# A change to a kernel

A Trainium2 kernel in raw Bass. Each change is traced through the code before it is run; then its result is given, and at the end why.

## The inputs

From the reference program:

~~~python
D_MODEL = 1024
BATCH = 1
SEQ = 256
DEPTH = 2
MEM_LEN = 256
EPS = 1e-6
SB_HEADS = 8
SB_HEAD_DIM = 64
SB_WIDTH = SB_HEADS * SB_HEAD_DIM
SB_BLOCK = 128
GLA_HEADS = 4
GLA_DK = 64
GLA_DV = 128
GLA_KW = GLA_HEADS * GLA_DK
GLA_VW = GLA_HEADS * GLA_DV
GLA_GATE_RANK = 16
GLA_GATE_TAU = 16.0
GLA_CHUNK = 64
CA_HEADS = 4
CA_HEAD_DIM = 128
CA_WIDTH = CA_HEADS * CA_HEAD_DIM
N_BRANCH = 3
IN_SPLITS = (SB_WIDTH, SB_WIDTH, SB_WIDTH, GLA_KW, GLA_KW, GLA_VW, GLA_GATE_RANK, GLA_VW, CA_WIDTH, N_BRANCH * D_MODEL)
IN_WIDTH = 3 * SB_WIDTH + 2 * GLA_KW + 2 * GLA_VW + GLA_GATE_RANK + CA_WIDTH + N_BRANCH * D_MODEL
D_FF = 2816
N_EXPERTS = 8
TOP_K = 2
D_FF_EXPERT = 3584
N_DENSE = (DEPTH + 1) // 2
N_MOE = DEPTH // 2
kernel_name = 'hybrid_sb_gla_memxattn_moe_trunk'
_drawn_inputs = setup_inputs
def setup_inputs(seed: int = 0) -> dict:
    key = jax.random.key(seed)
    ks = jax.random.split(key, 24)
    f32 = jnp.float32
    L = DEPTH
    def nrm(k, shape, fan_in):
        return jax.random.normal(k, shape, f32) * (fan_in ** -0.5)
    def gain(k, shape):
        return 1.0 + 0.1 * jax.random.normal(k, shape, f32)
    return {
        'x': jax.random.normal(ks[0], (BATCH, SEQ, D_MODEL), f32),
        'mem': jax.random.normal(ks[1], (BATCH, MEM_LEN, D_MODEL), f32),
        'mix_norm_g': gain(ks[2], (L, D_MODEL)),
        'w_in': nrm(ks[3], (L, D_MODEL, IN_WIDTH), D_MODEL),
        'sb_q_g': gain(ks[4], (L, SB_HEAD_DIM)),
        'sb_k_g': gain(ks[5], (L, SB_HEAD_DIM)),
        'gla_a_up': nrm(ks[6], (L, GLA_GATE_RANK, GLA_KW), GLA_GATE_RANK),
        'gla_a_b': 0.1 * jax.random.normal(ks[7], (L, GLA_KW), f32),
        'gla_o_g': gain(ks[8], (L, GLA_DV)),
        'ca_q_g': gain(ks[9], (L, CA_HEAD_DIM)),
        'ca_k_g': gain(ks[10], (L, CA_HEAD_DIM)),
        'mem_norm_g': gain(ks[11], (L, D_MODEL)),
        'w_mem_kv': nrm(ks[12], (L, D_MODEL, 2 * CA_WIDTH), D_MODEL),
        'w_br_sb': nrm(ks[13], (L, SB_WIDTH, D_MODEL), SB_WIDTH),
        'w_br_gla': nrm(ks[14], (L, GLA_VW, D_MODEL), GLA_VW),
        'w_br_ca': nrm(ks[15], (L, CA_WIDTH, D_MODEL), CA_WIDTH),
        'w_out': nrm(ks[16], (L, D_MODEL, D_MODEL), D_MODEL),
        'ffn_norm_g': gain(ks[17], (L, D_MODEL)),
        'ff_w_gate_up': nrm(ks[18], (N_DENSE, D_MODEL, 2 * D_FF), D_MODEL),
        'ff_w_down': nrm(ks[19], (N_DENSE, D_FF, D_MODEL), D_FF),
        'moe_w_router': nrm(ks[20], (N_MOE, D_MODEL, N_EXPERTS), D_MODEL),
        'moe_w_gate_up': nrm(ks[21], (N_MOE, N_EXPERTS, D_MODEL, 2 * D_FF_EXPERT), D_MODEL),
        'moe_w_down': nrm(ks[22], (N_MOE, N_EXPERTS, D_FF_EXPERT, D_MODEL), D_FF_EXPERT),
    }
def setup_inputs(seed=0):
    import zlib
    import numpy as np
    out = dict(_drawn_inputs(seed))
    spreads = {}
    factors = {'ca_q_g': 2.844}
    for name, (base, spread) in spreads.items():
        noise = np.random.default_rng([zlib.crc32(name.encode()), seed]).standard_normal(out[name].shape)
        drawn = base * np.exp(spread * noise) if base else spread * noise
        out[name] = __import__('jax').numpy.asarray(drawn.astype(out[name].dtype))
    for name, factor in factors.items():
        out[name] = (out[name] * factor).astype(out[name].dtype)
    return out
~~~

## The kernel

This version passes the check below. Parts that the changes do not touch are left out, as marked.

~~~python
from contextlib import ExitStack
import concourse.bass as bass
from concourse import mybir
F32 = mybir.dt.float32
F32R = mybir.dt.float32r
I32 = mybir.dt.int32
U32 = mybir.dt.uint32
ALU = mybir.AluOpType
ACT = mybir.ActivationFunctionType
AX = mybir.AxisListType
P = 128
SEQ, DM, MEM = 256, 1024, 256
# ... lines 13 to 16 left out
BW = 512
# ... lines 18 to 21 left out
D_FF, EXPERTS, D_EXP = 2816, 8, 3584
C_SBQ, C_SBK, C_SBV, C_GQK, C_GV = 0, BW, 2 * BW, 3 * BW, 4 * BW
C_GA = C_GV + GLA_HEADS * GLA_DV
C_GR = C_GA + GATE_RANK
C_CAQ = C_GR + GLA_HEADS * GLA_DV
# ... lines 27 to 33 stand in the diff
EXP_SLAB = 2048
EXP_RAW, LOAD = 21, 3
FIRST_RAW = EXP_RAW + 1
TRIPLES = (6, 0, 1, 2, 3, 4, 5)
PLACES = [LOAD * t + n for t in TRIPLES for n in range(LOAD)] + [EXP_RAW]
# ... lines 39 to 42 left out
STEP = [(c, min(DM, D_EXP - c)) for c in range(0, D_EXP, DM)]
STEPS = len(STEP)
GU = [KT * 2 * w // EXP_SLAB for _, w in STEP]
DN = [w // P * DM // EXP_SLAB for _, w in STEP]
EXP_SLABS = sum(GU) + sum(DN)
SINGLE_SLOTS = 2
SINGLE = SINGLE_SLOTS * EXP_SLABS
END = EXP_SLABS - 2 * LOAD
HT = DM // P
LANE, LANES = 32, 4
PAIR, HALVES = 2 * LANE, 2
# ... lines 54 to 59 stand in the diff
def column(n):
    return slice(n, n + 1) if type(n) is int else bass.ds(n, 1)
def is_first(i):
    return type(i) is int and i == 0
WIDE_BLOCKS, FEW_BLOCKS = 3, 2
CAP, FEW = WIDE_BLOCKS * LANE, FEW_BLOCKS * LANE
# ... lines 66 to 69 left out
SLOTS = EXPERTS + OVER
# ... lines 71 to 73 left out
class Product:
    def __init__(self, name, layer, kind, lhs, slabs, width, banks, taker):
# ... lines 76 to 84 left out
        self.set_groups(sizes, {i for i, k in enumerate(sizes) if k > 1})
# ... lines 86 to 88 left out
def product_table(w_in, w_mem_kv, w_br, w_out, ff_gu, ff_down):
# ... lines 90 to 94 left out
        p.before = [q for q in table if q.banks & banks][-3:]
# ... lines 96 to 100 left out
    def cols(name, layer, w, c, width, lhs, taker, pair=None):
# ... lines 102 to 110 left out
        add(name, layer, "cols", lhs, slabs, width, pairs[pair], taker)
# ... lines 112 to 114 left out
    for l in range(LAYERS):
        cols("mem_k", l, w_mem_kv[l], 0, BW, "xt0", "act")
        for name, c in (("sb_q", C_SBQ), ("sb_k", C_SBK), ("sb_v", C_SBV)):
            cols(name, l, w_in[l], c, BW, "xt1", "act")
        cols("mem_v", l, w_mem_kv[l], BW, BW, "xt0", "act")
        for name, c, width in (("gla_qk", C_GQK, BW), ("ca_q", C_CAQ, BW), ("gla_v", C_GV, BW),
                               ("gla_a", C_GA, GATE_RANK), ("gla_r", C_GR, BW)):
            cols(name, l, w_in[l], c, width, "xt1", "act")
        for b in range(BRANCHES):
            for h in range(2):
                cols(f"gate{h}", l, w_in[l], C_GATE + b * DM + h * BW, BW, "xt1", "act")
            rows(f"branch{b}", l, w_br[b][l], 0, 4, f"ot{b % 2}", four)
        rows("out", l, w_out[l], 0, KT, "xt0", four)
        if l == 0:
            for part in FF_PARTS:
                for c, width in part:
                    cols("ff_gate", l, ff_gu, c, width, "xt0", "act", 0)
                    cols("ff_up", l, ff_gu, D_FF + c, width, "xt0", "dve", 1)
# ... lines 133 to 135 left out
def trunk(nc, x_in, mem_in, mix_norm_g, w_in, sb_q_g, sb_k_g, gla_a_up, gla_a_b, gla_o_g, ca_q_g,
          ca_k_g, mem_norm_g, w_mem_kv, w_br_sb, w_br_gla, w_br_ca, w_out, ffn_norm_g, ff_gate_up,
          ff_down, moe_router, moe_slabs, out):
    table = product_table(w_in, w_mem_kv, (w_br_sb, w_br_gla, w_br_ca), w_out, ff_gate_up[0],
                          ff_down[0])
    flat = [s for p in table for s in p.slabs]
    PRE = len(flat)
# ... lines 143 to 145 left out
    with ExitStack() as ctx:
        def sb(name, shape, dt=F32):
            return ctx.enter_context(nc.sbuf_tensor(name, shape, dt))
        def sem(name):
            return ctx.enter_context(nc.semaphore(name))
# ... lines 151 to 155 left out
        half = sb("half", [P, 16])
# ... lines 157 to 195 left out
        exp_raw = sb("exp_raw", [P, EXP_RAW, EXP_SLAB])
        yf = sb("yf", [P, 2, WIDE_BLOCKS * OUT], F32R)
        hs = sb("hs", [P, WIDE_BLOCKS * STEP[0][1] // LANES])
# ... lines 199 to 207 left out
        exp_slots = [exp_raw[:, n, :] for n in range(EXP_RAW)] + [exp_extra[:, :]]
        route_x = exp_raw[:, 19, :].rearrange("p (t k c) -> p t k c", t=NT, k=KT)
# ... lines 210 to 255 left out
        before, excess, start_at = sm(464, E), sm(472, E), sm(480, E)
# ... lines 257 to 261 left out
        ps = ctx.enter_context(nc.psum_tensor("ps", [P, 4 * BW], F32))
        raw_ready = [sem(f"raw_ready{i}") for i in range(RAW)]
        hi_ready, lo_ready, slab_used = sem("hi_ready"), sem("lo_ready"), sem("slab_used")
        taken = {"act": sem("act_took"), "dve": sem("dve_took"), "rows": sem("tile_took")}
        tile_done, left_done = sem("tile_done"), sem("left_done")
        side_ready, side_free = sem("side_ready"), sem("side_free")
        first_tile = [sem("mem_tile0_loaded"), sem("mem_tile1_loaded")]
        mem_saved, mem_back = sem("mem_saved"), sem("mem_back")
        mem_rows_loaded = sem("mem_rows_loaded")
        mem_rows_turned, mem_gain_ready = sem("mem_rows_turned"), sem("mem_gain_ready")
        x_loaded, gain_loaded, gains_loaded = (sem(n) for n in (
            "x_loaded", "gain_loaded", "gains_loaded"))
        consts = sem("consts")
        norm_sq, norm_ms, norm_rs, norm_done = (sem(f"norm_{n}") for n in ("sq", "ms", "rs", "done"))
        turn_ready, turn_hi, turn_lo = sem("turn_ready"), sem("turn_hi"), sem("turn_lo")
        head_ms, head_rs, head_scaled, head_done = (sem(f"head_{n}") for n in (
            "ms", "rs", "scaled", "done"))
        sb_sp, sb_uu, sb_um, sb_min, sb_exp, sb_wm, sb_hi, sb_tri, sb_u_hi, sb_u_lo = (
            sem(f"sb_{n}") for n in ("softplus", "u", "u_masked", "arg", "weight", "weight_masked",
                                     "hi", "tri", "u_hi", "u_lo"))
        gla_lg, gla_la, gla_exp, gla_dec, gla_sc, gla_zero, gla_mask, gla_state, \
            gla_o, gla_scaled, gla_hi = (sem(f"gla_{n}") for n in (
                "lg", "la", "exp", "dec", "scores", "zero", "masked", "states", "o",
                "scaled", "hi"))
        ca_max, ca_exp, ca_scaled, ca_pt, ca_ptv, ca_hi = (sem(f"ca_{n}") for n in (
            "max", "exp", "scaled", "pT_act", "pT_dve", "hi"))
        branch_lo = sem("branch_lo")
        merge_step = sem("merge_step")
        ff_h, ff_hi, ff_lo = (sem(f"ff_{n}") for n in ("h", "hi", "lo"))
        act_step, dve_step, pool_step = sem("act_step"), sem("dve_step"), sem("pool_step")
        r_const, r_assign, r_gap, r_wd, r_table = (sem(f"route_{n}") for n in (
            "consts", "assigned", "gap", "weights", "table"))
        route_loaded, route_h, route_turned, route_act, route_dve, route_logit, route_pos, \
            route_count = (sem(f"route_{n}") for n in (
                "w_loaded", "h", "turned", "x_act", "x_dve", "logits", "positions", "counts"))
        sel_ready, route_sum, route_folded = sem("sel_ready"), sem("route_sum"), sem("route_folded")
        route_part, route_copied = sem("route_parts"), sem("route_copied")
        gathered, x_ready, pos_ready, selt_turned, selt_ready = (sem(n) for n in (
# ... lines 300 to 306 stand in the diff
        more_ready = [sem(f"more_ready{i}") for i in range(EXP_RAW // LOAD)]
        end_ready = [sem(f"end_ready{i}") for i in range(EXP_SLABS - END)]
        last_half_ready = sem("last_half_ready")
        def load_ready(i, j):
            rounds = EXP_SLABS // EXP_RAW
# ... lines 312 to 314 left out
            each = sum(n < END for n in range(j % EXP_RAW, EXP_SLABS, EXP_RAW))
            return i * (16 * each) + 16 * (known + j // EXP_RAW + 1 - each * len(BLOCKS_AT))
        def place(i, j):
            n = i * EXP_SLABS + j if type(i) is int else SINGLE
            return PLACES[(n + TURN) % FIRST_RAW if n < SINGLE else j % EXP_RAW]
# ... lines 320 to 325 stand in the diff
            elif j % LOAD == 0:
                pe.wait_ge(more_ready[j % EXP_RAW // LOAD], load_ready(i, j))
        def token_banks(i, blocks):
            return [range(b, min(b + (1 if is_first(i) else 2), blocks))
                    for b in range(0, blocks, 1 if is_first(i) else 2)]
        def token_column(i, b):
            if is_first(i):
                return (b + 1) * BW
            return DM + (BW if type(i) is int and i == 1 else 0) + b * OUT
        def banks_before(i):
            known = min(i, len(BLOCKS_AT)) if type(i) is int else len(BLOCKS_AT)
            return sum(len(token_banks(n, b)) for n, b in enumerate(BLOCKS_AT[:known])) + (i - known)
# ... lines 338 to 347 left out
        def hidden_rows(s, blocks, pairs):
            w = lanes_wide(s)
            if pairs:
                return hs[:, 0:blocks * w].rearrange("p (k b c) -> p b k c", b=blocks, c=LANE)
            return hs[:, 0:blocks * w].rearrange("p (b c) -> p b c", c=w)
        def paired(i):
            return not is_first(i)
        def half_rows(a, h):
            return a[h * PAIR:(h + 1) * PAIR]
        def lane(a, g):
            return a[g * LANE:(g + 1) * LANE]
        def raw_slot(j):
            return w_raw[:, j % RAW, :]
        def raw_columns(s):
            dst = raw_slot(s)[:, 0:sizes[s]]
            if len(flat[s].shape) == 3:
                return dst.rearrange("p (k n) -> p k n", k=flat[s].shape[1])
            return dst
# ... lines 366 to 413 left out
        def split_slabs(p, splits_until, side, take, edge):
            for g, group in enumerate(p.groups):
# ... lines 416 to 449 left out
        LEFT, RIGHT = slice(0, BW), slice(BW, DM)
        LEFT_K, RIGHT_K = slice(0, KT // 2), slice(KT // 2, KT)
        start_x = [a[:, :, :].rearrange("p t c -> p (t c)") for a in (tok, sq)]
        gain_columns = pa[:, 3 * BW:3 * BW + LAYERS * KT]
        def gain_halves(s):
            for p in table:
                if p.name in ("mem_k", "mem_v") and p.first <= s < p.end:
                    per = SLAB // p.width
                    k = p.layer * KT + (s - p.first) * per
                    return [(slice(n * p.width, (n + 1) * p.width), mem_gain[:, k + n:k + n + 1])
                            for n in range(per)]
            return []
        def turned_half(t, half):
            return ps[:, t * DM:(t + 1) * DM][:, half].rearrange("p (k t) -> p k t", t=P)
# ... lines 464 to 477 left out
        def hidden_tile(p):
            c = [q for q in table if q.name == "ff_up"].index(p)
            part = [x for x in FF_PARTS if FF_BLOCKS[c] in x][0]
            return (FF_BLOCKS[c][0] - part[0][0]) // P
# ... lines 482 to 487 stand in the diff
            last_gate = [p for p in table if p.name == "gate1"][-1]
            def after_last(*turn):
                return max(s + 1 for s in range(PRE - RAW, PRE) if s % RAW in turn)
            def first_slabs():
                for j in (21, 0, 1, 2, 3, 4, 20, 5, 6, 7, 17, 18, 8, 9, 10, 13, 11, 14, 12, 15, 16, 19):
# ... lines 493 to 498 left out
                    elif j == 20:
                        sp.wait_ge(slab_used, branch1.end)
                    elif j == 5:
                        sp.wait_ge(branch_lo, BRANCHES + 3)
                    elif j == 17:
                        sp.wait_ge(slab_used, last_gate.end)
# ... lines 505 to 510 left out
                    elif j == 13:
                        sp.wait_ge(slab_used, after_last(3, 4))
                    elif j == 11:
                        sp.wait_ge(lo_ready, after_last(4))
                        sp.wait_ge(slab_used, after_last(0))
                    elif j == 14:
                        sp.wait_ge(slab_used, after_last(0, 1))
                    elif j == 12:
                        sp.wait_ge(slab_used, after_last(1, 2))
                    elif j == 15:
                        sp.wait_ge(slab_used, after_last(2, 3))
                    elif j == 16:
                        sp.wait_ge(slab_used, after_last(4))
# ... lines 524 to 526 left out
                    n = (PLACES.index(j) - TURN) % FIRST_RAW
                    sp.dma_start(exp_slots[j], moe_slabs[0, n // LOAD, :, n % LOAD, :])\
                        .then_inc(first_ready[n], 16)
                    yield
            def single_slabs(e, i, js):
                for j in js:
                    sp.wait_ge(slab_used, i * EXP_SLABS + (PRE + j + 1 - FIRST_RAW))
# ... lines 534 to 539 stand in the diff
                    sp.wait_ge(slab_used, i * EXP_SLABS + (PRE + j + LOAD - EXP_RAW))
                    n, at = j % EXP_RAW, place(i, j)
                    sp.dma_start(exp_raw[:, at:at + LOAD, :].rearrange("p a n -> p (a n)"),
                                 moe_slabs[bass.ds(e, 1), j // LOAD]
                                 .rearrange("e p a n -> (e p) (a n)"))\
                        .then_inc(more_ready[n // LOAD], 16)
                for j in range(end, EXP_SLABS):
                    sp.wait_ge(slab_used, i * EXP_SLABS + (PRE + j + 1 - EXP_RAW))
                    src = moe_slabs[bass.ds(e, 1), j // LOAD, :, j % LOAD, :].rearrange("e p n -> (e p) n")
                    dst = exp_slots[place(i, j)]
                    if j < EXP_SLABS - 1:
                        sp.dma_start(dst, src).then_inc(end_ready[j - END], 16)
                        continue
                    sp.dma_start(dst[:, 0:DM], src[:, 0:DM]).then_inc(end_ready[j - END], 16)
# ... lines 554 to 560 stand in the diff
                    sp.dma_start(mem_turned[:, :], mem_parts).then_inc(mem_saved, 16)
                if s == last_down.first + RAW:
                    sp.wait_ge(slab_used, last_up.end)
                    sp.dma_start(mem_parts, mem_turned[:, :]).then_inc(mem_back, 16)
                if s == 8 * RAW:
                    sp.dma_start(route_w[:, :, :], moe_router[0].rearrange("(k p) n -> p k n", p=P))\
                        .then_inc(route_loaded, 16)
                    with nc.allow_non_contiguous_dma(reason="1024 numbers, once"):
# ... lines 569 to 575 stand in the diff
                sp.dma_start(raw_columns(s), src).then_inc(raw_ready[s % RAW], 16)
                for _ in range(EARLY.get(PRE - s, 0)):
                    next(first)
            for _ in first:
                pass
            single_slabs(0, 0, range(FIRST_RAW, EXP_SLABS))
# ... lines 582 to 588 stand in the diff
            with sp.Fori(len(BLOCKS_AT), slots) as i:
                e = sp.value_load(slot_i[0:1, bass.ds(i + 1, 1)], min_val=0, max_val=EXPERTS - 1)
                expert_slabs(e, i)
            for n in range(2 * NT):
                t, half = n // 2, (LEFT, RIGHT)[n % 2]
                sp.wait_ge(last_added, n + 1)
                sp.dma_start(result[:, t, half], xs[:, t, half]).then_inc(stored, 16)
            sp.wait_ge(stored, 2 * NT * 16)
        @block.gpsimd
        def _(pool):
# ... lines 599 to 610 left out
            def start():
                link(pool.memset(half[:, :], -0.5))
# ... lines 613 to 617 left out
                pool.wait_ge(raw_ready[1], 16)
                load_gain(0)
            def mixer_gains(l):
                for i, (g, n) in enumerate(((sb_q_g, SB_DH), (sb_k_g, SB_DH), (gla_o_g, GLA_DV),
# ... lines 622 to 648 left out
            def inverse_root(rstd=nrstd):
                nonlocal norms
                for t in range(NT):
                    norms += 1
                    pool.wait_ge(norm_ms, norms)
                    pool.tensor_tensor(rstd[:, t:t + 1], nms[:, t:t + 1], half[:, 0:1], ALU.pow)\
# ... lines 655 to 776 left out
            for n, r in enumerate(RANK_OF_SLOT):
# ... lines 778 to 784 left out
        def _(act):
# ... lines 786 to 791 left out
            def split(s):
                act.wait_ge(raw_ready[s % RAW], 16 * (s // RAW + 1))
                if s >= SPLIT:
                    act.wait_ge(slab_used, s - SPLIT + 1)
                n = sizes[s]
                dst, raw = w_hi[:, s % SPLIT, 0:n], raw_slot(s)[:, 0:n]
                for cols, scale in gain_halves(s):
                    if s == 0:
                        act.wait_ge(mem_gain_ready, 1)
                    ins = act.activation(dst[:, cols], raw[:, cols], ACT.Copy, scale=scale)
# ... lines 802 to 806 left out
                act.activation(dst, raw, ACT.Copy).then_inc(hi_ready, 1)
            done = 0
            def splits_until(n):
                nonlocal done
                while done < min(n, PRE):
# ... lines 812 to 829 left out
            def turned(dst, banks, t):
                nonlocal turns
                turns += 1
                act.wait_ge(turn_ready, turns)
                act.activation(dst[:, 0, :, t * P:(t + 1) * P],
                               banks[:, t * DM:(t + 1) * DM].rearrange("p (k t) -> p k t", k=KT),
                               ACT.Copy).then_inc(turn_hi, 1)
# ... lines 837 to 844 stand in the diff
                splits_until(2)
            def x_norm(l):
                if l == 0:
                    splits_until(3)
# ... lines 849 to 872 left out
            def route_left(t, turns):
                act.wait_ge(route_turned, turns)
                act.activation(route_x[:, t, LEFT_K, :], turned_half(t, LEFT), ACT.Copy)\
# ... lines 876 to 892 left out
            def bank(p, t):
# ... lines 894 to 897 left out
            def product(p, side, finish):
# ... lines 899 to 904 left out
                act.wait_ge(slab_used, p.end)
# ... lines 906 to 916 left out
                if p.name in NORMED:
                    for t in range(NT):
                        act.activation(tok[:, t, :], bank(p, t), ACT.Copy, scale=root(t))
                        ins = act.activation(sq[:, t, :], bank(p, t), ACT.Square, scale=root(t))
                    ins.then_inc(taken["act"], 1)
                    return
                if p.name == "gla_a":
                    at = min(p.banks) * BW
                    act.activation(gaT[0:2 * GATE_RANK, :], pa[0:2 * GATE_RANK, at:at + SEQ],
                                   ACT.Copy)\
                        .then_inc(taken["act"], 1)
                    return
                dst, func = {"mem_v": (cv, ACT.Copy), "sb_v": (sv, ACT.Copy),
                             "gla_qk": (gqk, ACT.Copy), "gla_v": (gv, ACT.Copy),
# ... lines 931 to 940 left out
                if func != ACT.Copy:
# ... lines 942 to 956 left out
            def sb_work(l):
                for c in range(SB_HEADS // 2):
                    k = 4 * l + c
                    exp_ln_table()
                    if k == 0:
                        act.wait_ge(consts, 2)
                        for n, a in enumerate((neg_tri, neg_one)):
                            act.activation(tri[:, n, :], a[:, :], ACT.Copy).then_inc(sb_tri, 1)
# ... lines 965 to 971 left out
                    act.activation(sb_parts[:, 0], sb_u, ACT.Copy).then_inc(sb_u_hi, 1)
# ... lines 973 to 981 left out
                    act.activation(ot[0][:, 0, c, :], ps[:, 0:SEQ], ACT.Copy).then_inc(sb_hi, 1)
                    yield
            def gla_work(l):
# ... lines 985 to 1003 left out
                for r in (0, GLA_CHUNK):
                    ins = act.activation(
                        scT[r:r + GLA_CHUNK, :, r:r + GLA_CHUNK],
                        ps[r:r + GLA_CHUNK, 2 * BW:4 * BW].rearrange("p (a i) -> p a i", a=8)
                        [:, :, r:r + GLA_CHUNK], ACT.Copy)
# ... lines 1009 to 1012 left out
                for par in range(2):
                    src = ps[:, par * BW:(par + 1) * BW].rearrange("p (b t d) -> p t b d", b=2, t=NT)
                    for dst, func in ((go, ACT.Copy), (sq[:, :, :], ACT.Square)):
# ... lines 1016 to 1023 left out
                for t in range(NT):
                    act.activation(ot[1][:, 0, :, t * P:(t + 1) * P],
                                   ps[:, t * BW:(t + 1) * BW].rearrange("p (h t) -> p h t", h=4),
                                   ACT.Copy, scale=head_gains[:, l, 2:3]).then_inc(gla_hi, 1)
                yield
            def ca_work(l):
# ... lines 1030 to 1045 left out
                act.activation(pT[:, 0, :, :].rearrange("p h t -> p (h t)"), ps[:, 0:2 * BW],
                               ACT.Copy).then_inc(ca_pt, 1)
# ... lines 1048 to 1050 left out
                act.activation(ot[0][:, 0, :, :].rearrange("p h t -> p (h t)"), ps[:, 0:2 * BW],
                               ACT.Copy).then_inc(ca_hi, 1)
                yield
            blocks = 0
            def ff_work(width, k0):
# ... lines 1056 to 1059 left out
                for t in range(NT):
                    act.activation(ht[:, 0, k0:k0 + n, t * P:(t + 1) * P],
                                   ps[:, t * BW:t * BW + width].rearrange("p (k t) -> p k t", k=n),
                                   ACT.Copy).then_inc(ff_hi, 1)
# ... lines 1064 to 1071 left out
            def route_copy(t):
                act.wait_ge(route_part, t + 1)
                act.activation(route_s[:, t, :], pa[:, t * DM:t * DM + P], ACT.Copy)\
# ... lines 1075 to 1082 left out
            def output(n, blocks):
                act.wait_ge(slab_used, n * EXP_SLABS + PRE)
                act.activation(yf[:, 0, 0:blocks * OUT], ps[:, 0:blocks * OUT], ACT.Copy)\
                    .then_inc(y_hi, 1)
            def expert(i, blocks, blocks_ago, blocks_next):
                used = i * EXP_SLABS + PRE
                if not is_first(i):
                    output(i, blocks_ago)
                for s in range(STEPS):
                    used += GU[s]
                    act.wait_ge(slab_used, used)
# ... lines 1094 to 1100 left out
            act.wait_ge(r_table, 1)
            slots = act.value_load(slot_i[0:1, 0:1], min_val=EXPERTS, max_val=SLOTS)
            for i in range(1, len(BLOCKS_AT)):
                expert(i, blocks_of(i), blocks_of(i - 1), blocks_of(i + 1))
# ... lines 1105 to 1113 stand in the diff
            def link(ins):
                nonlocal steps
                steps += 1
                ins.then_inc(dve_step, 1)
                dve.wait_ge(dve_step, steps)
            done = 0
            def splits_until(n):
                nonlocal done
                while done < min(n, PRE):
# ... lines 1123 to 1126 left out
                    for cols, scale in gain_halves(s):
                        ins = dve.scalar_tensor_tensor(out=dst[:, cols], in0=raw[:, cols],
                                                       scalar=scale, in1=hi[:, cols].bitcast(F32),
# ... lines 1130 to 1240 left out
            def take(p, t):
# ... lines 1242 to 1245 left out
                elif not last_out(p):
                    dve.wait_ge(slab_used, p.end)
                count = NT * (p.nth - 1) + t + 1
                if last_out(p) and t == NT - 1:
                    dve.wait_ge(left_done, 1)
                    dve.tensor_tensor(xs[:, t, LEFT], pa[:, t * DM:t * DM + BW],
                                      xs[:, t, LEFT], ALU.add).then_inc(route_sum, 1)
# ... lines 1253 to 1256 left out
                    dve.wait_ge(slab_used, p.end)
                    dve.tensor_tensor(xs[:, t, RIGHT], pa[:, t * DM + BW:(t + 1) * DM],
                                      xs[:, t, RIGHT], ALU.add).then_inc(route_sum, 1)
# ... lines 1260 to 1263 left out
                if p.name == "out" and t == NT - 1:
# ... lines 1265 to 1267 left out
                    dve.tensor_tensor(xs[:, t, RIGHT], pa[:, t * DM + BW:(t + 1) * DM],
                                      xs[:, t, RIGHT], ALU.add).then_inc(taken["rows"], 1)
# ... lines 1270 to 1289 left out
            def product(p, side, finish):
# ... lines 1291 to 1297 left out
                dve.wait_ge(slab_used, p.end)
# ... lines 1299 to 1382 left out
            def gla_work(l):
# ... lines 1384 to 1398 left out
                for t in range(NT):
                    v = ps[:, t * BW:(t + 1) * BW].rearrange("p (a b t) -> p a b t", a=2, b=2)
                    cols = slice(t * P, (t + 1) * P)
# ... lines 1402 to 1442 left out
                for t in range(NT):
                    cols = slice(t * P, (t + 1) * P)
# ... lines 1445 to 1489 left out
            def ff_work(width, k0):
# ... lines 1491 to 1494 left out
                for t in range(NT):
                    cols = slice(t * P, (t + 1) * P)
# ... lines 1497 to 1628 left out
            def choose(i, blocks):
                dve.wait_ge(selt_turned, i + 1)
                rows = [row_no[:, b:b + 1] for b in range(blocks)]
                for b, row in enumerate([pair_row] + rows[2:] if paired(i) else rows):
# ... lines 1633 to 1638 left out
            def output_lo(n, blocks):
                dve.wait_ge(y_hi, n)
                dve.tensor_tensor(yf[:, 1, 0:blocks * OUT], ps[:, 0:blocks * OUT],
                                  yf[:, 0, 0:blocks * OUT].bitcast(F32), ALU.subtract)\
                    .then_inc(y_ready, 1)
            def expert(i, blocks, blocks_ago, blocks_next):
                used = i * EXP_SLABS + PRE
                if not is_first(i):
                    output_lo(i, blocks_ago)
                for s in range(STEPS):
# ... lines 1649 to 1651 left out
                    dve.wait_ge(slab_used, used)
# ... lines 1653 to 1657 left out
                    dve.transpose(hf[:, s % 2, 0:n], hs[:, 0:n]).then_inc(e_turned, 1)
# ... lines 1659 to 1664 left out
            expert(0, blocks_of(0), 0, blocks_of(1))
            dve.wait_ge(r_table, 1)
            slots = dve.value_load(slot_i[0:1, 0:1], min_val=EXPERTS, max_val=SLOTS)
            for i in range(1, len(BLOCKS_AT)):
# ... lines 1669 to 1677 stand in the diff
                        .then_inc(last_added, 1)
        @block.tensor
        def _(pe):
            frees = 0
# ... lines 1682 to 1703 left out
            def idle_turns(n, bank):
                for _ in range(n):
                    pe.matmul(pa[:, bank * BW:bank * BW + P], ident[:, :], ident[:, :], start=True,
# ... lines 1707 to 1758 left out
            def idle_passes(n, bank):
                for _ in range(n):
                    pe.matmul(pa[:, bank * BW:(bank + 1) * BW], xt0[:, 0, 0, 0:P],
# ... lines 1762 to 1769 left out
            def product(p, side, finish):
# ... lines 1771 to 1850 left out
                def multiply_halves(group, t):
                    for c in range(2):
                        for i, n in enumerate(group):
# ... lines 1854 to 1859 left out
                            if c == 1:
                                ins.then_inc(slab_used, 1)
# ... lines 1862 to 1867 left out
                for g, group in enumerate(p.groups):
                    if g not in p.by_tile:
                        if p is table[0] and g < 2:
                            multiply_first(g).then_inc(slab_used, 1)
# ... lines 1872 to 1875 left out
                        multiply(group[0], range(NT)).then_inc(slab_used, 1)
                        side()
                        continue
                    for t in range(NT):
# ... lines 1880 to 1886 left out
                        for i, n in enumerate(group):
# ... lines 1888 to 1892 left out
                            if t == NT - 1:
                                ins.then_inc(slab_used, 1)
# ... lines 1895 to 1965 left out
            def gla_work(l):
# ... lines 1967 to 1995 left out
                for b in range(2):
                    for t in range(NT):
                        for h in range(2):
                            r = slice(h * GLA_DK, (h + 1) * GLA_DK)
                            cols = slice(t * P, (t + 1) * P)
# ... lines 2001 to 2122 left out
            def gather(n, blocks):
                ends = [part[-1] for part in token_banks(n, blocks)]
                for b in range(blocks):
                    at = token_column(n, b)
                    for t in range(NT):
                        if b == 0:
                            pe.wait_ge(sel_ready, n * NT + (t + 1))
                        for g in range(LANES):
                            ins = mm(lane(ps, g)[:, at:at + OUT],
                                     sel[:, t, b * LANE:(b + 1) * LANE],
                                     hn[:, t, g * OUT:(g + 1) * OUT],
# ... lines 2134 to 2137 left out
            def scatter_slot(n, blocks):
# ... lines 2139 to 2141 left out
                for t in range(NT):
                    for part in range(2 if pairs else 0):
                        for g in (0, 2, 1, 3):
                            c, n = g * BW + t * OUT, g % 2 * OUT
                            ins = mm(ps[:, c:c + OUT],
                                     half_rows(selT, g // 2)[:, 0, t * P:(t + 1) * P],
                                     half_rows(yf, g // 2)[:, part, n:n + OUT],
                                     part == 0 and t == 0, part == 1 and blocks == 2)
                    for part in range(2 if pairs and blocks > 2 else 0):
                        for g in range(LANES):
                            c = g * BW + t * OUT
                            ins = mm(ps[:, c:c + OUT], lane(selT, g)[:, 1, t * P:(t + 1) * P],
                                     lane(yf, g)[:, part, BW:BW + OUT], False, part == 1)
                    for b in range(0 if pairs else blocks):
                        for part in range(2):
                            for g in range(LANES):
                                c = g * BW + t * OUT
                                ins = mm(ps[:, c:c + OUT],
                                         lane(selT, g)[:, b, t * P:(t + 1) * P],
                                         lane(yf, g)[:, part, b * OUT:(b + 1) * OUT],
                                         b == 0 and part == 0 and t == 0,
# ... lines 2163 to 2177 stand in the diff
                pe.wait_ge(pos_ready, i + 1)
                for t in range(NT):
                    ins = mm(ps[:, DM + t * P:DM + (t + 1) * P],
                             pos_now[:, t:t + 1].broadcast_to([P, P]), ident[:, :], t == 0, True)
                ins.then_inc(selt_turned, 1)
            def expert(i, blocks, blocks_ago, blocks_next):
                j = 0
                def gate_and_up(s, part):
# ... lines 2186 to 2189 left out
                    for q in part:
                        wait_slab(pe, i, j)
                        for kk in range(n):
                            k = q * n + kk
                            for b in range(blocks):
                                for m, bank in enumerate(banks):
                                    if s == 0 and k == 0 and b == bank[0]:
                                        pe.wait_ge(x_ready, banks_before(i) + (m + 1))
                                for g in range(LANES):
                                    c = kk * LANES * w + g * w
                                    ins = mm(lane(pa, g)[:, b * BW:b * BW + w],
                                             xf[:, (b * KT + k) * LANE:(b * KT + k + 1) * LANE],
                                             exp_slots[place(i, j)][:, c:c + w],
                                             k == 0, k == KT - 1)
                        ins.then_inc(slab_used, 1)
                        j += 1
                def down(s, part):
# ... lines 2207 to 2212 left out
                    for qs in (part[a:a + each] for a in range(0, len(part), each)):
                        for m, q in enumerate(qs):
# ... lines 2215 to 2217 left out
                            for kk in range(n):
                                k = q * n + kk
                                if kk == 1 and j + m == EXP_SLABS - 1 and type(i) is not int:
                                    pe.wait_ge(last_half_ready, i * 16 + 16 * (1 - len(BLOCKS_AT)))
                                for h in range(HALVES):
                                    c, at = kk * DM + h * BW, k * blocks * LANE
                                    ins = mm(half_rows(ps, h)[:, 0:BW], hf[:, s % 2, at:at + PAIR],
                                             exp_slots[place(i, j + m)][:, c:c + BW],
                                             first and k == 0, last and k == HT_END - 1)
                            if blocks == FEW_BLOCKS:
                                ins.then_inc(slab_used, 1)
                        for m, q in enumerate(qs):
                            if not paired(i):
                                wait_slab(pe, i, j + m)
                            elif blocks == FEW_BLOCKS:
                                break
                            for kk in range(n):
                                k = q * n + kk
                                for b in range(2 if paired(i) else 0, blocks):
                                    at = (k * blocks + b if paired(i) else b * chunks + k) * LANE
                                    for g in range(LANES):
                                        c = kk * DM + g * OUT
                                        ins = mm(lane(ps, g)[:, b * OUT:(b + 1) * OUT],
                                                 hf[:, s % 2, at:at + LANE],
                                                 exp_slots[place(i, j + m)][:, c:c + OUT],
                                                 first and k == 0 and b * OUT % BW == 0,
                                                 last and k == HT_END - 1)
                            ins.then_inc(slab_used, 1)
# ... lines 2246 to 2270 left out
            slots = pe.value_load(slot_i[0:1, 0:1], min_val=EXPERTS, max_val=SLOTS)
            for i in range(1, len(BLOCKS_AT)):
                expert(i, blocks_of(i), blocks_of(i - 1), blocks_of(i + 1))
            with pe.Fori(len(BLOCKS_AT), slots) as i:
                expert(i, FEW_BLOCKS, FEW_BLOCKS, FEW_BLOCKS)
# ... lines 2276 to 2282 stand in the diff
def expert_slabs_in_order(gate_up, down):
    import numpy as np
    slabs = np.empty((EXPERTS, EXP_SLABS, P, EXP_SLAB), gate_up.dtype)
    j = 0
# ... lines 2287 to 2294 left out
        both = gate_up.reshape(EXPERTS, LANES, KT, LANE, 2, D_EXP)[:, :, :, :, :, c:c + w]
        both = both.transpose(0, 2, 1, 3, 4, 5)
        both = both.reshape(EXPERTS, KT, P, 2, LANES, w // LANES).transpose(0, 1, 2, 4, 3, 5)
# ... lines 2298 to 2307 left out
    slabs = slabs.reshape(EXPERTS, EXP_SLABS // LOAD, LOAD, P, EXP_SLAB)
    return np.ascontiguousarray(slabs.transpose(0, 1, 3, 2, 4))
def kernel(**inputs):
# ... lines 2311 to 2316 left out
    for name in _INS + ["moe_slabs"]:
        if name == "moe_slabs":
# ... lines 2319 to 2328 left out
~~~

## The check

Each version is built for the chip and then run in the instruction-level simulator with its race detector on. The run must end, and the outputs must be finite and agree with the reference within bounds. A version can fail by a data race, a semaphore race, a deadlock, NaN or inf, wrong values, a read of memory that it has not written, or a refusal by the build. The simulator fills memory that was never written with NaN and refuses most reads of bytes that still belong to an earlier tile.

## Change 1, to the kernel above

~~~diff
--- before.py
+++ after.py
@@ -27,7 +27,7 @@
 C_GATE = C_CAQ + CA_HEADS * CA_DH
 SLAB = 1024
 RAW, SPLIT = 5, 5
-FIRST_ACT = 1
+FIRST = 1
 AHEAD = SPLIT - 1
 CA_DELAY = 4
 GROUP = 4
@@ -54,6 +54,7 @@
 OUT = DM // LANES
 HT_END = STEP[-1][1] // P
 assert EXP_SLABS % EXP_RAW == 0 and EXP_RAW % LOAD == 0
+EARLY_SINGLE = 8 * LOAD
 TURN = (EXP_RAW - SINGLE) % FIRST_RAW
 def blocks_of(i):
     return BLOCKS_AT[i] if type(i) is int and i < len(BLOCKS_AT) else FEW_BLOCKS
@@ -300,7 +301,7 @@
             "gathered", "x_ready", "pos_ready", "selt_turned", "selt_ready"))
         e_silu, e_h, e_turned, y_ready, scattered, added = (sem(n) for n in (
             "e_silu", "e_h", "e_turned", "y_ready", "scattered", "added"))
-        y_hi, last_y = sem("y_hi"), sem("last_y")
+        y_hi, last_y, last_y_right = sem("y_hi"), sem("last_y"), sem("last_y_right")
         last_added = sem("last_added")
         stored, tail_scattered = sem("stored"), sem("tail_scattered")
         first_ready = [sem(f"first_ready{i}") for i in range(FIRST_RAW)]
@@ -320,6 +321,8 @@
         def wait_slab(pe, i, j):
             if type(i) is int and i * EXP_SLABS + j < SINGLE:
                 n = i * EXP_SLABS + j
+                if i == 1 and j >= EARLY_SINGLE:
+                    n -= j % LOAD
                 pe.wait_ge(first_ready[n % FIRST_RAW], 16 * (n // FIRST_RAW + 1))
             elif j >= END and type(i) is not int:
                 pe.wait_ge(end_ready[j - END], i * 16 + 16 * (1 - len(BLOCKS_AT)))
@@ -482,6 +485,8 @@
         @block.sync
         def _(sp):
             sp.dma_start(start_x[0], memory_in[:, 0, :]).then_inc(first_tile[0], 16)
+            for s in range(FIRST):
+                sp.dma_start(raw_columns(s), flat[s]).then_inc(raw_ready[s % RAW], 16)
             sp.dma_start(start_x[1], memory_in[:, 1, :]).then_inc(first_tile[1], 16)
             EARLY = {24: 1, 20: 1, 16: 1, 15: 1, 13: 1, 12: 1, 10: 1, 4: 1, 3: 1, 2: 1, 1: 2}
             branch1 = [p for p in table if p.name == "branch1"][-1]
@@ -534,6 +539,14 @@
                     sp.dma_start(exp_slots[place(i, j)], moe_slabs[bass.ds(e, 1), j // LOAD, :, j % LOAD, :]
                                  .rearrange("e p n -> (e p) n"))\
                         .then_inc(first_ready[(i * EXP_SLABS + j) % FIRST_RAW], 16)
+            def triple_slabs(e, i, js):
+                for j in js:
+                    at = place(i, j)
+                    sp.wait_ge(slab_used, i * EXP_SLABS + (PRE + j + LOAD - FIRST_RAW))
+                    sp.dma_start(exp_raw[:, at:at + LOAD, :].rearrange("p a n -> p (a n)"),
+                                 moe_slabs[bass.ds(e, 1), j // LOAD]
+                                 .rearrange("e p a n -> (e p) (a n)"))\
+                        .then_inc(first_ready[(i * EXP_SLABS + j) % FIRST_RAW], 16)
             def expert_slabs(e, i):
                 end = EXP_SLABS if type(i) is int else END
                 for j in range(0, end, LOAD):
@@ -554,7 +567,7 @@
                     sp.dma_start(dst[:, DM:], src[:, DM:]).then_inc(last_half_ready, 16)
             first = first_slabs()
             for s, src in enumerate(flat):
-                if s == FIRST_ACT + 2:
+                if s == FIRST + 2:
                     sp.dma_start(xs[:, :, :], tokens).then_inc(x_loaded, 16)
                 if s == 2 * RAW:
                     sp.wait_ge(turn_lo, NT)
@@ -569,7 +582,7 @@
                         sp.dma_start(route_g[:, :],
                                      ffn_norm_g[LAYERS - 1].rearrange("(k p) -> p k", p=P))\
                             .then_inc(route_loaded, 16)
-                if s < FIRST_ACT:
+                if s < FIRST:
                     continue
                 if s >= RAW:
                     sp.wait_ge(lo_ready, s - RAW + 1)
@@ -582,7 +595,8 @@
             sp.wait_ge(r_table, 1)
             slots = sp.value_load(slot_i[0:1, 0:1], min_val=EXPERTS, max_val=SLOTS)
             e = sp.value_load(slot_i[0:1, 2:3], min_val=0, max_val=EXPERTS - 1)
-            single_slabs(e, 1, range(EXP_SLABS))
+            single_slabs(e, 1, range(EARLY_SINGLE))
+            triple_slabs(e, 1, range(EARLY_SINGLE, EXP_SLABS, LOAD))
             for i in range(SINGLE_SLOTS, len(BLOCKS_AT)):
                 e = sp.value_load(slot_i[0:1, i + 1:i + 2], min_val=0, max_val=EXPERTS - 1)
                 expert_slabs(e, i)
@@ -837,8 +851,6 @@
             def start():
                 act.dma_start(mem_rows[:, :], mem_norm_g.rearrange("l (k p) -> (l k) p", p=P))\
                     .then_inc(mem_rows_loaded, 16)
-                for s in range(FIRST_ACT):
-                    act.dma_start(raw_columns(s), flat[s]).then_inc(raw_ready[s % RAW], 16)
                 turned(xt0, ps, 0)
                 splits_until(1)
                 turned(xt0, ps, 1)
@@ -1105,9 +1117,8 @@
             with act.Fori(len(BLOCKS_AT), slots) as i:
                 expert(i, FEW_BLOCKS, FEW_BLOCKS, FEW_BLOCKS)
             act.wait_ge(slab_used, slots * EXP_SLABS + PRE)
-            for b in range(FEW_BLOCKS):
-                cols = slice(b * OUT, (b + 1) * OUT)
-                act.activation(hs[:, cols], ps[:, cols], ACT.Copy).then_inc(last_y, 1)
+            act.activation(half_rows(hs, 0)[:, 0:BW], half_rows(ps, 0)[:, 0:BW], ACT.Copy)\
+                .then_inc(last_y, 1)
         @block.vector
         def _(dve):
             steps = 0
@@ -1669,9 +1680,11 @@
                 expert(i, blocks_of(i), blocks_of(i - 1), blocks_of(i + 1))
             with dve.Fori(len(BLOCKS_AT), slots) as i:
                 expert(i, FEW_BLOCKS, FEW_BLOCKS, FEW_BLOCKS)
+            dve.wait_ge(slab_used, slots * EXP_SLABS + PRE)
+            dve.tensor_copy(half_rows(hs, 1)[:, 0:BW], half_rows(ps, 1)[:, 0:BW]).then_inc(last_y_right, 1)
             for t, bank in enumerate((pa, ps)):
-                dve.wait_ge(tail_scattered, t + 1)
-                for half in (LEFT, RIGHT):
+                for h, half in enumerate((LEFT, RIGHT)):
+                    dve.wait_ge(tail_scattered, HALVES * t + h + 1)
                     dve.scalar_tensor_tensor(out=xs[:, t, half], in0=bank[:, half],
                                              scalar=slot_comb[:, t, column(slots)],
                                              in1=xs[:, t, half], op0=ALU.mult, op1=ALU.add)\
@@ -2163,15 +2176,15 @@
                                          b == blocks - 1 and part == 1)
                 ins.then_inc(scattered, 1)
             def scatter_last(t, bank):
-                for n in range(FEW_BLOCKS):
+                for h in range(HALVES):
                     if t == 0:
-                        pe.wait_ge(last_y, n + 1)
-                    for h in range(HALVES):
+                        pe.wait_ge((last_y, last_y_right)[h], 1)
+                    for n in range(FEW_BLOCKS):
                         c = h * BW + n * OUT
                         ins = mm(bank[:, c:c + OUT],
                                  half_rows(selT, h)[:, 0, t * P:(t + 1) * P].bitcast(F32),
                                  half_rows(hs, h)[:, n * OUT:(n + 1) * OUT], n == 0, True)
-                return ins
+                    ins.then_inc(tail_scattered, 1)
             def turn_choice(i):
                 if not is_first(i):
                     pe.wait_ge(added, i * NT + NT)
@@ -2276,7 +2289,7 @@
             pe.wait_ge(x_ready, banks_before(slots + 1))
             pe.wait_ge(selt_ready, slots)
             for t, bank in enumerate((pa, ps)):
-                scatter_last(t, bank).then_inc(tail_scattered, 1)
+                scatter_last(t, bank)
 _INS = ["x", "mem", "mix_norm_g", "w_in", "sb_q_g", "sb_k_g", "gla_a_up", "gla_a_b", "gla_o_g",
         "ca_q_g", "ca_k_g", "mem_norm_g", "w_mem_kv", "w_br_sb", "w_br_gla", "w_br_ca", "w_out",
         "ffn_norm_g", "ff_w_gate_up", "ff_w_down", "moe_w_router"]
~~~

### Trace

**1. Hunks in order.**
- `FIRST_ACT` becomes `FIRST`, still 1.
- `EARLY_SINGLE = 8 * LOAD` = 24 is new.
- A semaphore `last_y_right` is added.
- `wait_slab`: for `i == 1`, `j >= 24`, the index falls back to the head of its triple.
- SP: slab 0's DMA (w_raw slot 0, `raw_ready[0]`) moves from ACT to SP, between the two memory tiles.
- `triple_slabs` loads three slabs per DMA into exp_raw, signalling `first_ready`. Slot 1 uses singles for j 0..23 and triples for 24..41.
- ACT start: the slab 0 DMA is removed.
- ACT tail: one copy of ps partitions 0..63, cols 0..511, into hs, with one `last_y`.
- DVE tail: a `slab_used` wait, then a copy of partitions 64..127, then four `tail_scattered` thresholds.
- PE `scatter_last`: h is now outermost, with an increment per h; the caller's increment is gone.

**2. Constants.** STEP widths are 1024, 1024, 1024, 512. GU is 8, 8, 8, 4 = 28 and DN is 4, 4, 4, 2 = 14, so EXP_SLABS = 42, SINGLE = 84 and END = 36. TURN = (21 - 84) % 22 = 3. PLACES is 18, 19, 20, 0, 1, ..., 17, 21.

**3. Do three consecutive slabs land in adjacent places?** `place` gives `PLACES[(n + TURN) % FIRST_RAW]`, n = 42 + j.
- j = 24: n = 66, 69 % 22 = 3, place 0, so 0..2.
- j = 27: 72 % 22 = 6, place 3.
- j = 33: 78 % 22 = 12, place 9.
- j = 39: n = 81, 84 % 22 = 18, place 15, so 15..17.

The slot outside exp_raw, 21, belongs to n = 62, j = 20, still a single. No triple crosses a wrap or reaches exp_extra. The source `moe_slabs[bass.ds(e, 1), j // LOAD]` has the form `expert_slabs` uses, and the host layout puts P before LOAD, matching `e p a n`.

**4. Is each triple's destination free?** The wait is `i * EXP_SLABS + (PRE + j + LOAD - FIRST_RAW)`. For j = 24 it is PRE + 47, so slabs 0..46 are used. Places have period 22, so 66, 67, 68 replace 44, 45, 46, all covered. For j = 39 it is PRE + 62, covering 59..61. The reuse is exactly guarded.

**5. Does the next slot still agree?** For i = 2, j = 0, the place is PLACES[0] = 18, last held by n = 63..65. Its wait is PRE + 84 + 3 - 21 = PRE + 66, which covers them. j = 3 takes place 0, held by 66..68, and waits for PRE + 69. Nothing is overwritten early.

**6. Semaphore arithmetic of the triples.** The producer increments `first_ready[n % 22]` for n = 66, 69, 72, 75, 78, 81: indices 0, 3, 6, 9, 12, 15. `first_ready[0]` gets n = 0, 22, 44, 66, so it reaches 64. PE for j = 25: n = 67 - 1 = 66, waiting for `first_ready[0]` at 16 * 4 = 64. For j = 41: n = 83 - 2 = 81, index 15, 64; its increments are 15, 37, 59, 81. Since 42 and 24 are multiples of 3, `j % LOAD` finds the right head.

Could two DMAs in flight fill one count? The triple at 66 is issued after slab 46 is used, and PE waited for slab 44's 48 before using it. The Trainium skill's DMA page warns about two DMAs sharing a semaphore in flight; here the earlier is complete and its wait passed. Each triple DMA increments only one semaphore, its head's; PE waits for the head through `n -= j % LOAD`, and later slots do not wait on `first_ready`, so unused fourth rounds such as those of indices 1 and 2 are never awaited.

**7. Can bigger loads deadlock?** The triple at n needs slab n - 20 used, while PE can have every slab through n - 1. A down step has at most four slabs, so a group in `qs` cannot hold back twenty. The last, n = 81, needs slab 61 used while 80 is already loadable. No cycle forms.

**8. Slab 0 on SP.** No wait guarded it on ACT, and w_raw slot 0 has no earlier user. Slab 5, the next user, follows `lo_ready` >= 1. ACT still waits `raw_ready[0]` >= 16 in `split`. The loop skips s = 0 by `if s < FIRST`, so it loads once. `x_loaded` is still issued at s = 3. Whether an omitted line names `FIRST_ACT` or `last_y` cannot be seen.

**9. ACT and DVE tail copies.** hs is 3 * 1024 / 4 = 768 columns of F32, so 512 fit. Down leaves output half h in `half_rows(ps, h)[:, 0:BW]`, rows of the block pair. The two copies cover the same 128 by 512 region as the old two. Both engines read ps bank 0 at once. Is that a conflict? ACT is on partitions 0..63 and DVE on 64..127, so the quadrants are {0, 1} and {2, 3}. The Trainium skill's PSUM page measures different quadrants of one bank as clean. The DVE copy has F32 input from PSUM and output to SBUF, both starting at partition 64, a legal form.

**10. Ordering of those copies.** The ps data come from PE's last down; `dve.wait_ge(slab_used, slots * EXP_SLABS + PRE)` is ACT's own expression, and DVE has `slots` from its value_load. Matmuls complete in order, so the last increment covers both halves. The earlier hs contents were read by `dve.transpose(hf..., hs...)`. Is the overwrite ordered on the same engine? The transpose increments `e_turned`; PE's down consumed hf before the final `slab_used`. PE's line waiting on `e_turned` is in an omitted stretch, but ACT's full-height overwrite relied on this same chain, and DVE's now has the identical threshold.

**11. PE scatter.** t = 0, h = 0 waits `last_y` >= 1 and reads hs partitions 0..63; h = 1 waits `last_y_right` >= 1 and reads 64..127. Each is incremented once. t = 0 writes pa, so DVE's outstanding read of ps bank 0 is not hit. t = 1, h = 0 writes ps bank 0 on all partitions, but PE has by then passed both waits, so both copies have ended.

**12. Accumulation order.** For a bank, n = 0 starts at columns 0..255 and clears bits; n = 1 without start writes 256..511, whose bits are clear, so it overwrites. Bank 0 takes h = 0 and bank 1 takes h = 1, so the two row tiles never share a bank within t. The old order gave the same values.

**13. Final adds.** `tail_scattered` goes 1, 2, 3, 4; DVE waits `HALVES * t + h + 1` = 1, 2, 3, 4. At 1 it reads pa columns 0..511 while PE writes 512..1023, another bank. At 3 the same holds in ps. xs updates keep four `last_added`, matching SP's four stores. The DVE wait on `slab_used` follows its whole loop and PE's down needs nothing after it, so it cannot lock.

**14. Weighing.** No fault follows from the printed lines. The riskiest new access is the DVE read of ps partitions 64..127 against PE's t = 1 write to bank 0; it is closed by `pe.wait_ge((last_y, last_y_right)[h], 1)` at t = 0, before any write to ps. The triple loads rest on step 6's counts. The forecast is that the version passes, with residual doubt in omitted lines.

Verdict before the run: it passes the check (chance of passing: 90 in 100).

### Result

The version passed the check. It also gave the right result on a Trainium2 chip.

## Why change 1 passed

A near version failed with a data race:

~~~text
PsumBankConflict: PSUM bank conflict (core 0): Activation READ(ps) and the earlier DVE READ(ps) both use PSUM bank 4, partitions 0-31, and nothing orders them: the earlier instruction is DVE instruction #670 and engine Activation is only synchronized with DVE instructions through #668.
Prior Instruction I-4614 : DVE TensorCopy wait:S[slab_used]>=R[DVE_tmp_4611] out=[dt.float32@hs_set+256:[[768, 128], [1, 256]]] in=[dt.float32@ps_set+256:[[2048, 128], [1, 256]]]  update:S[last_y_right]++1
[cut]
~~~

From that version to this one:

~~~diff
--- before.py
+++ after.py
@@ -1118,5 +1118,6 @@
                 expert(i, FEW_BLOCKS, FEW_BLOCKS, FEW_BLOCKS)
             act.wait_ge(slab_used, slots * EXP_SLABS + PRE)
-            act.activation(hs[:, 0:OUT], ps[:, 0:OUT], ACT.Copy).then_inc(last_y, 1)
+            act.activation(half_rows(hs, 0)[:, 0:BW], half_rows(ps, 0)[:, 0:BW], ACT.Copy)\
+                .then_inc(last_y, 1)
         @block.vector
         def _(dve):
@@ -1681,5 +1682,5 @@
                 expert(i, FEW_BLOCKS, FEW_BLOCKS, FEW_BLOCKS)
             dve.wait_ge(slab_used, slots * EXP_SLABS + PRE)
-            dve.tensor_copy(hs[:, OUT:2 * OUT], ps[:, OUT:2 * OUT]).then_inc(last_y_right, 1)
+            dve.tensor_copy(half_rows(hs, 1)[:, 0:BW], half_rows(ps, 1)[:, 0:BW]).then_inc(last_y_right, 1)
             for t, bank in enumerate((pa, ps)):
                 for h, half in enumerate((LEFT, RIGHT)):
@@ -2176,8 +2177,7 @@
                 ins.then_inc(scattered, 1)
             def scatter_last(t, bank):
-                if t == 0:
-                    pe.wait_ge(last_y, 1)
-                    pe.wait_ge(last_y_right, 1)
                 for h in range(HALVES):
+                    if t == 0:
+                        pe.wait_ge((last_y, last_y_right)[h], 1)
                     for n in range(FEW_BLOCKS):
                         c = h * BW + n * OUT
~~~

The easiest place to break is the tail, where ACT and DVE copy the last output out of the same PSUM bank. Both are released by `slab_used` at `slots * EXP_SLABS + PRE`, and nothing orders one copy after the other. The line that keeps it right is `dve.tensor_copy(half_rows(hs, 1)[:, 0:BW], half_rows(ps, 1)[:, 0:BW])`, paired with ACT's `half_rows(ps, 0)[:, 0:BW]`: DVE reads partitions 64 to 127 and ACT partitions 0 to 63, so they share no 32-partition quadrant.

The near version split by columns. ACT read `ps[:, 0:OUT]` and DVE read `ps[:, OUT:2 * OUT]`, each 256 F32 columns on all 128 partitions. Both column ranges lie in one 2 KiB bank of 512 F32. The message names exactly this pair: both READ(ps), bank 4, partitions 0-31, with DVE's input printed as `ps_set+256`. Disjoint bytes do not help.

The rule is in the skill's PSUM page: two different engines on one bank and quadrant at once collide, reads against reads included, while different quadrants of one bank ran clean. The message applies the same rule. Before the change, ACT made both copies itself, so no pair of engines existed.

The trace in hindsight. The forecast was right. Step 9 decided it: it asked whether both engines reading one bank conflict and closed it with quadrants {0, 1} against {2, 3}. The near version's message shows that two reads of one bank conflict on shared partitions, and this version's pass shows that the split by quadrants does not.

Recounted and agreeing: 42 slabs, `TURN` 3, waits PRE + 47 and PRE + 62, `first_ready[0]` at 64, and `tail_scattered` 1 to 4.

Step 10 rested on an omitted `e_turned` wait and on the older ACT overwrite; step 8 left open omitted uses of `FIRST_ACT` and `last_y`. The pass settles both for the simulator, and the chip run gave the right result.

To carry over. When a PSUM copy is shared between ACT and DVE with no wait between them, check bank and 32-partition quadrant of each read: a column split inside one bank conflicts even for two reads, while a split into partitions 0 to 63 and 64 to 127 does not.
